# A change to a kernel

A Trainium2 kernel in Tile. Each change is traced through the code before it is run; then its result is given, and at the end why.

## The inputs

From the reference program:

~~~python
D_MODEL = 1024
BATCH = 1
SEQ = 2048
DEPTH = 1
HEAD_DIM = 64
SB_HEADS = 8
SB_WIDTH = SB_HEADS * HEAD_DIM
DIFF_HEADS = 4
DIFF_QK_WIDTH = DIFF_HEADS * 2 * HEAD_DIM
DIFF_V_DIM = 2 * HEAD_DIM
DIFF_WIDTH = DIFF_HEADS * DIFF_V_DIM
BLOCK_Q = 128
NORM_EPS = 1e-6
SPLIT_SIZES = (SB_WIDTH, SB_WIDTH, SB_WIDTH, SB_WIDTH,
               DIFF_QK_WIDTH, DIFF_QK_WIDTH, DIFF_WIDTH, DIFF_WIDTH,
               D_MODEL, D_MODEL)
IN_COLS = sum(SPLIT_SIZES)
kernel_name = "stickbreak_diffattn_gated_hybrid"
_drawn_inputs = setup_inputs
def setup_inputs(seed: int = 0) -> dict:
    key = jax.random.key(seed)
    ks = jax.random.split(key, 14)
    f32 = jnp.float32
    nrm = lambda k, shape, s: jax.random.normal(k, shape, f32) * s
    return {
        "x": nrm(ks[0], (BATCH, SEQ, D_MODEL), 1.0),
        "pre_norm_g": 1.0 + nrm(ks[1], (DEPTH, D_MODEL), 0.02),
        "w_in": nrm(ks[2], (DEPTH, D_MODEL, IN_COLS), D_MODEL ** -0.5),
        "b_gate": nrm(ks[3], (DEPTH, 2 * D_MODEL), 0.02),
        "lambda_q1": nrm(ks[4], (DEPTH, HEAD_DIM), 0.1),
        "lambda_k1": nrm(ks[5], (DEPTH, HEAD_DIM), 0.1),
        "lambda_q2": nrm(ks[6], (DEPTH, HEAD_DIM), 0.1),
        "lambda_k2": nrm(ks[7], (DEPTH, HEAD_DIM), 0.1),
        "subln_g": 1.0 + nrm(ks[8], (DEPTH, DIFF_V_DIM), 0.02),
        "w_o_sb": nrm(ks[9], (DEPTH, SB_WIDTH, D_MODEL), SB_WIDTH ** -0.5),
        "w_o_diff": nrm(ks[10], (DEPTH, DIFF_WIDTH, D_MODEL), DIFF_WIDTH ** -0.5),
        "w_out": nrm(ks[11], (DEPTH, D_MODEL, D_MODEL), D_MODEL ** -0.5),
        "post_norm_g": 1.0 + nrm(ks[12], (DEPTH, D_MODEL), 0.02),
    }
def setup_inputs(seed=0):
    import zlib
    import numpy as np
    out = dict(_drawn_inputs(seed))
    spreads = {}
    factors = {'b_gate': 8.0,
     'lambda_k1': 3.14,
     'lambda_q2': 3.304,
     'subln_g': 4.951,
     'post_norm_g': 4.086}
    for name, (base, spread) in spreads.items():
        noise = np.random.default_rng([zlib.crc32(name.encode()), seed]).standard_normal(out[name].shape)
        drawn = base * np.exp(spread * noise) if base else spread * noise
        out[name] = __import__('jax').numpy.asarray(drawn.astype(out[name].dtype))
    for name, factor in factors.items():
        out[name] = (out[name] * factor).astype(out[name].dtype)
    return out
~~~

## The kernel

This version passes the check below. Parts that the changes do not touch are left out, as marked.

~~~python
from contextlib import ExitStack
import concourse.bass as bass
import concourse.tile as tile
from concourse import mybir
from concourse.masks import make_identity
from concourse._compat import with_exitstack
F32 = mybir.dt.float32
F32R = mybir.dt.float32r
BF16 = mybir.dt.bfloat16
F16 = mybir.dt.float16
I32 = mybir.dt.int32
AF = mybir.ActivationFunctionType
ALU = mybir.AluOpType
AX = mybir.AxisListType
PSUM = bass.MemoryType.PSUM
DRAM = bass.MemoryType.DRAM
P = 128
S = 2048
DM = 1024
NC = DM // P
HALF = 1024
CH = 512
CQ = 256
# ... lines 24 to 47 stand in the diff
    nc = tc.nc
    x2, out2, w2 = x[0], out[0], w_in[0]
# ... lines 50 to 56 stand in the diff
    psP = ctx.enter_context(tc.tile_pool(name="psP", bufs=2, space=PSUM))
    ident = const.tile([P, P], F32, name="ident")
    make_identity(nc, ident)
    identb = const.tile([P, P], BF16, name="identb")
    nc.vector.tensor_copy(identb, ident)
    maskb = const.tile([P, P], BF16, name="maskb")
    nc.gpsimd.memset(maskb, 0.0)
    nc.gpsimd.affine_select(maskb, maskb, pattern=[[-1, P]], compare_op=ALU.is_gt, fill=-BIG, base=0, channel_multiplier=1)
    ones = const.tile([P, 1], F32, name="ones")
    nc.vector.memset(ones, 1.0)
    tc.cur_priority += 1000
    gpre = const.tile([P, NC], F32, name="gpre")
    bg = const.tile([P, 16], F32, name="bg")
    sg08 = const.tile([P, 1], F32, name="sg08")
    with nc.allow_non_contiguous_dma(reason="small vectors"):
        with tc.high_priority():
            nc.sync.dma_start(gpre, pre_g[0].rearrange("(c p) -> p c", p=P))
# ... lines 74 to 97 stand in the diff
    uh_dram = [dram.tile([P, S], F32R, name=f"uh_dram{i}") for i in range(8)]
    ul_dram = [dram.tile([P, S], F32R, name=f"ul_dram{i}") for i in range(8)]
    vcarry = const.tile([P, NPAIR], F32, name="vcarry")
    nc.vector.memset(vcarry, 0.0)
    def rsqrt(v, n, name):
        y = small.tile([P, 8], I32, name=f"{name}_y", tag="rs_y")[:, :n]
        t = small.tile([P, 8], F32, name=f"{name}_t", tag="rs_t")[:, :n]
        nc.vector.tensor_scalar(y, v.bitcast(I32), 1, None, ALU.logical_shift_right)
        nc.vector.tensor_scalar(y, y, -1.0, 1597463007.0, ALU.mult, ALU.add)
        yf = y.bitcast(F32)
        for _ in range(3):
            nc.vector.tensor_mul(t, yf, yf)
            nc.vector.scalar_tensor_tensor(t, t, -0.5, v, ALU.mult, ALU.mult)
            nc.vector.scalar_tensor_tensor(yf, t, 1.5, yf, ALU.add, ALU.mult)
        return yf
    class lane:
        def __init__(self, off):
            self.off = off
        def __enter__(self):
            tc.cur_priority = tc.cur_priority + self.off
        def __exit__(self, *e):
            tc.cur_priority = tc.cur_priority - self.off
    def copy(dst, src):
        nc.sync.dma_start(dst.bitcast(F32), src.bitcast(F32))
    def split_w(src, hi, lo, raw):
        nc.sync.dma_start(raw, src)
# ... lines 124 to 129 stand in the diff
        hi = wpool.tile([P, 8, P], F32R, name=f"{name}_hi", tag="w_hi")
        lo = wpool.tile([P, 8, P], F32R, name=f"{name}_lo", tag="w_lo")
        src = w2[:, col:col + P].rearrange("(c p) n -> p c n", p=P)
        for k in range(2):
            cs = slice(4 * k, 4 * k + 4)
            split_w(src[:, cs, :], hi[:, cs, :], lo[:, cs, :], wpool.tile([P, 4, P], F32, name=f"{name}_raw{k}", tag="raw"))
        return hi, lo
    def mm3(ps, w, r, cs):
# ... lines 138 to 163 stand in the diff
        rstd = rsqrt(v, 4, f"xr_{hf}_{gl}")
        for r in range(4):
            nc.vector.tensor_scalar_mul(xs[r], xs[r], rstd[:, r:r + 1])
        return xs
    def build_h(hf, gl, xs):
        hh = hpool.tile([P, NC, CH], F32R, name=f"hh_{hf}_{gl}", tag="hh")
        hl = hpool.tile([P, NC, CH], F32R, name=f"hl_{hf}_{gl}", tag="hl")
        for c in range(NC):
            pool, tag = ((psP, "pj"), (psS, "S"))[c % 2]
            ps = pool.tile([P, CH], F32, name=f"hps_{hf}_{gl}_{c}", tag=tag)
            with lane(LATER):
                for r in range(4):
# ... lines 176 to 206 stand in the diff
        for gl in range(2):
            ps = proj_ps(w, hf, gl, f"{name}_ps{gl}")
            q1s = [T([P, CH], F32R, f"{name}_1_{gl}_{hd}", "Q") for hd in range(2)]
            q2 = T([P, CH], F32R, f"{name}_2_{gl}", "Q")
            for hd in range(2):
                own, other = (slice(0, 64), slice(64, 128)) if hd == 0 else (slice(64, 128), slice(0, 64))
                q1 = q1s[hd]
                nc.scalar.activation(q1[own], ps[own], AF.Copy, scale=scale)
                if scale == 1.0:
                    nc.vector.tensor_sub(q2[own], ps[own], q1[own].bitcast(F32))
                else:
                    nc.vector.scalar_tensor_tensor(q2[own], ps[own], scale, q1[own].bitcast(F32), ALU.mult, ALU.subtract)
                copy(q1[other], q1[own])
                q[hd][gl] = (q1, q2[own])
            yield
    def proj_z(hf, gl, w, name):
        ps = proj_ps(w, hf, gl, name)
        sg = T([P, CH], F32, f"{name}_sg", "dv")
        nc.scalar.activation(sg, ps, AF.Sigmoid)
        zs = T([P, CH], F32, f"{name}_zs", "zs")
        nc.vector.tensor_mul(zs, ps, sg)
        return zs
    def side(hf):
        def z(d):
            w = load_w(OFF["df_z"] + d * P, f"zd{hf}{d}_w")
            for gl in range(2):
                t0 = hf * HALF + gl * CH
                zs = proj_z(hf, gl, w, f"zd{hf}{d}{gl}")
                nc.sync.dma_start(z_dram[d][:, t0:t0 + CH], zs)
                yield
        def g(k):
            w = load_w(OFF["g"] + k * P, f"g{hf}{k}_w")
            for gl in range(2):
                t0 = hf * HALF + gl * CH
                ps = proj_ps(w, hf, gl, f"g{hf}{k}{gl}")
                zs = T([P, CH], F32, f"g{hf}{k}{gl}_s", "zs")
                nc.scalar.activation(zs, ps, AF.Identity, bias=bg[:, k:k + 1])
                nc.sync.dma_start(g_dram[k][:, t0:t0 + CH], zs)
                yield
        return [z(d) for d in range(NDIFF)] + [g(k) for k in range(16)]
    def sb_project(p, hf):
        n = f"s{hf}{p}"
# ... lines 249 to 258 stand in the diff
                nc.scalar.activation(vt, ps, AF.Copy)
                dv = T([P, CH], F32, f"{n}dv{gl}", "dv")
                nc.vector.tensor_sub(dv[:, 0:1], vcarry[:, p:p + 1], vt[:, 0:1])
                nc.vector.tensor_sub(dv[:, 1:], vt[:, 0:CH - 1], vt[:, 1:])
                nc.vector.tensor_copy(vcarry[:, p:p + 1], vt[:, CH - 1:])
                pt = psP.tile([P, 4, P], F32, name=f"{n}vps{gl}", tag="pj")
# ... lines 265 to 280 stand in the diff
                t0 = hf * HALF + gl * CH
                zs = proj_z(hf, gl, w, f"{n}z{gl}")
                nc.sync.dma_start(zb_dram[p][:, t0:t0 + CH], zs)
                yield
        return [proj_q(st, OFF["sb_q"] + p * P, hf, 1.0, f"{n}q"), proj_k(st, OFF["sb_k"] + p * P, hf, 2 * p, f"{n}k"), v(), z()], st
    def store_u(u, idx, t0, name):
        uh = T([P, CH], F32R, f"{name}_uh", "Th")
        ul = T([P, CH], F32R, f"{name}_ul", "Tl")
        nc.scalar.activation(uh, u, AF.Copy)
        nc.vector.tensor_sub(ul, u, uh.bitcast(F32))
# ... lines 291 to 306 stand in the diff
        O = psO.tile([P, CH], F32, name=f"{n}_O", tag="O")
        prev = None
        for kc in range(G, -1, -1):
            R = [T([P, 2, CH], F32, f"{n}_R{kc}{k}", "row") for k in range(2)]
            for r in range(4):
                w = P * (r + 1) if kc == G else CH
                ww = max(w, 256)
                qs = slice(r * P, (r + 1) * P)
                ps = psS.tile([P, CH], F32, name=f"{n}_S{kc}{r}", tag="S")
                qk(ps, K, q, qs, kc * CH, ww, hd, kc != G)
                if kc == G:
                    nc.tensor.matmul(ps[:, qs], identb, maskb, start=False, stop=True)
                bg_ = T([P, 2, CH], F32, f"{n}_b{kc}{r}", "row")
                b, g = bg_[:, 0, :w], bg_[:, 1, :w]
                nc.scalar.activation(b, ps[:, :w], AF.Sigmoid, scale=SCALE)
                nc.scalar.activation(g, ps[:, :w], AF.Sigmoid, scale=-SCALE)
                init = 0.0 if kc == G else prev[r // 2][:, r % 2, 0:1]
                nc.vector.tensor_tensor_scan(R[r // 2][:, r % 2, :w][:, ::-1], g[:, ::-1], b[:, ::-1], init, ALU.mult, ALU.subtract)
            prev = R
            for j in range(4):
# ... lines 327 to 333 stand in the diff
                if m0 < c0:
                    nc.gpsimd.memset(hi[:, m0:c0].bitcast(F32), 0.0)
# ... lines 336 to 345 stand in the diff
        nc.vector.tensor_add(u[own], O[own], u[own])
    def sb_attend(p, hf, st):
        us = [T([P, CH], F32, f"u{hf}{p}{gl}", "u") for gl in range(2)]
        for hd in range(2):
            for gl in range(2):
                yield from sb_group(p, hf, hd, gl, st["K"][hd], st["V"][hd], st["Q"][hd][gl], us[gl])
        for gl in range(2):
            t0 = hf * HALF + gl * CH
            zt = load_z(zb_dram[p], t0, f"uz{hf}{p}{gl}")
            nc.vector.tensor_mul(us[gl], us[gl], zt)
            store_u(us[gl], p, t0, f"us{hf}{p}{gl}")
    def df_project(d, hf):
        n = f"d{hf}{d}"
# ... lines 359 to 369 stand in the diff
                nc.scalar.activation(vt, ps, AF.Copy)
                pt = psP.tile([P, 4, P], F32, name=f"{n}vps{gl}", tag="pj")
                with lane(LATER):
# ... lines 373 to 383 stand in the diff
        K, Q = st["K"], st["Q"]
        bm, bd = bias
        i = 8 * hf + ii
        L = P * (i + 1)
        gl, qs = ii // 4, slice((ii % 4) * P, (ii % 4 + 1) * P)
        units = [(c, min(HALF, L - c)) for c in range(0, L, HALF)]
        l2 = small.tile([P, 4], F32, name=f"{n}_l2_{ii}", tag="dl2")
        rows = [[T([P, HALF], F32, f"{n}_row{m}{k}_{ii}", "row") for k in range(len(units))] for m in range(2)]
        mxs = [small.tile([P, 8], F32, name=f"{n}_mx{m}_{ii}", tag="mx") for m in range(2)]
        ck = key_chunks(L)
        for ci, (c0, w) in enumerate(ck):
            pss = [psS.tile([P, CH], F32, name=f"{n}_S{ii}{m}{ci}", tag="S") for m in range(2)]
            for part in range(2):
                for m in range(2):
                    qk_part(part, pss[m], K[m], Q[m][gl], qs, c0, max(w, 256), m, part == 1)
            for m in range(2):
                b0 = S - P - P * i + c0
                own = P if ci == len(ck) - 1 else 0
# ... lines 402 to 407 left out
        for m in range(2):
            mx = mxs[m]
            if n_mx:
                nc.vector.tensor_reduce(mx[:, 5:6], mx[:, :n_mx], axis=AX.X, op=ALU.max)
                nc.vector.tensor_scalar(mx[:, 7:8], mx[:, 5:6], mx[:, 6:7], -1.0, ALU.max, ALU.mult)
            else:
                nc.vector.tensor_scalar(mx[:, 7:8], mx[:, 6:7], -1.0, None, ALU.mult)
        one = l1[:, ii:ii + 1]
        sums = [[one, l2[:, 0:1]]] if len(units) == 1 else [[l2[:, 2:3], l2[:, 0:1]], [l2[:, 3:4], l2[:, 1:2]]]
        for k, (c, w) in enumerate(units):
            for m in range(2):
                nc.scalar.activation(rows[m][k][:, :w], rows[m][k][:, :w], AF.Exp, bias=mxs[m][:, 7:8], accum_out=sums[k][m])
        if len(units) == 2:
            nc.vector.tensor_add(one, l2[:, 2:3], l2[:, 3:4])
            nc.vector.tensor_add(l2[:, 0:1], l2[:, 0:1], l2[:, 1:2])
# ... lines 423 to 429 stand in the diff
        V = st["V"]
        i = 8 * hf + ii
        for j0 in range(0, i, 2):
            pt = psT.tile([P, CH], F32, name=f"{n}_T{ii}{j0}", tag="T")
            edge = j0 + 1 == i
# ... lines 435 to 441 stand in the diff
                nc.gpsimd.memset(hi[:, 2 * P:3 * P].bitcast(F32), 0.0)
                nc.gpsimd.memset(lo[:, 2 * P:3 * P].bitcast(F32), 0.0)
            for cs in (slice(0, 2 * P), slice(3 * P, 4 * P)) if edge else (slice(0, CH),):
                nc.scalar.activation(hi[:, cs], pt[:, cs], AF.Copy)
# ... lines 446 to 463 stand in the diff
        for gl in range(2):
            t0 = hf * HALF + gl * CH
            O = psO.tile([P, CH], F32, name=f"{n}_O{gl}", tag="O")
            rows = []
            for ii in range(4 * gl, 4 * gl + 4):
                rows.append(df_row(d, hf, ii, st, (bm, bd), l1))
                if ii % 2:
                    df_pair(d, hf, ii, st, rows, O[:, (ii % 4 - 1) * P:(ii % 4 + 1) * P])
                    rows = []
                yield 8 * hf + ii + 1
            zt = load_z(z_dram[d], t0, f"{n}_z{gl}")
            sq = T([P, CH], F32, f"{n}_sq{gl}", "vt")
            u = T([P, CH], F32, f"{n}_u{gl}", "u")
            nc.scalar.activation(sq, O, AF.Square)
            nc.vector.scalar_tensor_tensor(u, O, sg08, zt, ALU.mult, ALU.mult)
            pq = psT.tile([P, CH], F32, name=f"{n}_UQ{gl}", tag="T")
# ... lines 480 to 483 left out
            nc.vector.tensor_scalar_mul(v, v, EPS)
            nc.vector.scalar_tensor_tensor(v, pq[:, 0:4], 1.0 / P, v, ALU.mult, ALU.add)
            rstd = rsqrt(v, 4, f"{n}_r{gl}")
            rb = T([P, 4, P], F32, f"{n}_rb{gl}", "dv")
            nc.vector.tensor_copy(rb, rstd.unsqueeze(2).to_broadcast([P, 4, P]))
            pt = psT.tile([P, CH], F32, name=f"{n}_UT{gl}", tag="T")
            for b in range(4):
                nc.tensor.transpose(pt[:, b * P:(b + 1) * P], rb[:, b, :], ident)
            nc.vector.tensor_mul(u, u, pt)
            store_u(u, 4 + d, t0, f"{n}us{gl}")
    def load_wo():
        tiles = []
        for m in range(2):
            lo = hpool.tile([P, NC, CH], F32R, name=f"wol{m}", tag="hl")
            hi = hpool.tile([P, NC, CH], F32R, name=f"woh{m}", tag="hh")
            cs = slice(m * CH, (m + 1) * CH)
            for c in range(NC):
                src = (w_o_sb, w_o_df)[c // 4][0][(c % 4) * P:(c % 4 + 1) * P, cs]
                split_w(src, hi[:, c, :], lo[:, c, :], T([P, CH], F32, f"wo_raw{m}{c}", "Q"))
            tiles.append((hi, lo))
        return tiles
    def load_wout():
        out_ = []
        for m in range(2):
# ... lines 508 to 538 stand in the diff
        for db in range(8):
            n = f"y{q}{db}"
            w = [t[:, :, (db % 4) * P:(db % 4 + 1) * P] for t in wo[db // 4]]
            ps = psP.tile([P, 2, CQ], F32, name=n, tag="pj")
            gt = T([P, 2, CQ], F32, f"{n}g", "zs")
            for br in range(2):
                nc.sync.dma_start(gt[:, br, :], g_dram[8 * br + db][:, t0:t0 + CQ])
                with lane(LATER):
                    mm3(ps[:, br, :], w, U, range(4 * br, 4 * br + 4))
            nc.scalar.activation(gt, gt, AF.Sigmoid)
            nc.vector.tensor_mul(gt, ps, gt)
            nc.gpsimd.tensor_add(gt[:, 0, :], gt[:, 0, :], gt[:, 1, :])
            nc.scalar.activation(mh[db], gt[:, 0, :], AF.Copy)
            nc.vector.tensor_sub(ml[db], gt[:, 0, :], mh[db].bitcast(F32))
        return mh, ml
    def finish(q, M, wt, pgb):
        t0 = q * CQ
        for tb in range(CQ // P):
            rs = slice(t0 + tb * P, t0 + (tb + 1) * P)
            ss = small.tile([P, 2], F32, name=f"oss{q}{tb}", tag="oss")
            xrs, ors = [], []
            for m in range(2):
                cs = slice(m * CH, (m + 1) * CH)
                xr = T([P, CH], F32, f"xr{q}{tb}{m}", "Th")
                nc.sync.dma_start(xr, x2[rs, cs])
                ps = psS.tile([P, CH], F32, name=f"o{q}{tb}{m}", tag="S")
                i = 0
                for c in range(NC):
                    for a, b in ((0, 0), (0, 1), (1, 0)):
                        nc.tensor.matmul(ps, M[a][c][:, tb * P:(tb + 1) * P], wt[m][b][c], start=i == 0, stop=i == 3 * NC - 1)
                        i += 1
                sq = T([P, CH], F32, f"osq{q}{tb}{m}", "vt")
                orow = T([P, CH], F32, f"or{q}{tb}{m}", "Tl")
                nc.scalar.activation(sq, ps, AF.Square, accum_out=ss[:, m:m + 1])
                nc.scalar.activation(orow, ps, AF.Copy)
                xrs.append(xr)
                ors.append(orow)
            v = small.tile([P, 1], F32, name=f"ov{q}{tb}", tag="ov")
            nc.vector.tensor_add(v, ss[:, 0:1], ss[:, 1:2])
            nc.vector.tensor_scalar(v, v, 1.0 / DM, EPS, ALU.mult, ALU.add)
            rstd = rsqrt(v, 1, f"orr{q}{tb}")
            for m in range(2):
                nc.vector.scalar_tensor_tensor(ors[m], ors[m], rstd, pgb[m], ALU.mult, ALU.mult)
# ... lines 582 to 645 stand in the diff
        wo = load_wo()
        M = merge(0, wo)
        wt = load_wout()
        pgb = [T([P, CH], F32, f"pgb{m}", "u") for m in range(2)]
        for m in range(2):
            nc.sync.dma_start(pgb[m], post_g[:, m * CH:(m + 1) * CH].to_broadcast((P, CH)))
        for q in range(S // CQ):
            M2 = merge(q + 1, wo) if q + 1 < S // CQ else None
            finish(q, M, wt, pgb)
            M = M2
_INS = ["x", "pre_norm_g", "w_in", "b_gate", "lambda_q1", "lambda_k1", "lambda_q2", "lambda_k2", "subln_g", "w_o_sb", "w_o_diff", "w_out", "post_norm_g"]
_OUTS = [((1, 2048, 1024), "float32")]
def kernel(**inputs):
# ... lines 659 to 665 left out
    for name in _INS:
        a = _np.ascontiguousarray(inputs[name])
        arrays[f"in_{name}_dram"] = a
        args.append(nc.dram_tensor(f"in_{name}_dram", a.shape, _mybir.dt.from_np(a.dtype), kind="ExternalInput").ap())
    for i, (shape, dtype) in enumerate(_OUTS):
        dt = _mybir.dt.from_np(_np.dtype(dtype))
        args.append(nc.dram_tensor(f"out_{i}_dram", shape, dt, kind="ExternalOutput").ap())
# ... lines 673 to 677 left out
~~~

## The check

Each version is built for the chip and then run in the instruction-level simulator with its race detector on. The run must end, and the outputs must be finite and agree with the reference within bounds. A version can fail by a data race, a semaphore race, a deadlock, NaN or inf, wrong values, a read of memory that it has not written, or a refusal by the build. The simulator fills memory that was never written with NaN and refuses most reads of bytes that still belong to an earlier tile. Tile gives a tile its slot at its first write; tiles of one tag take their slots in the order in which the code first writes them, while other ready work may be reordered; a deadlock over slots is found when the kernel is built. The race detector takes semaphore waits and drains, with what follows from them, as order. Queue order serves between TensorE's matmuls and transposes, except in the row-tile case below; on another engine it does not order a compute instruction's write after an earlier compute instruction's read, whatever the distance. It also counts as data races, when nothing orders them, two engines on one PSUM bank and 32-partition quadrant, reads included; two matmuls from different row tiles of one tiling mode into one bank and quadrant; and two Pool instructions in which different Q7 cores both read or both write the same 16 partitions, the cores being counted from each operand's start partition. A wait on an engine's compute instruction covers its earlier compute instructions. Most reads of SBUF or PSUM bytes last written under another tensor's name are refused, padding included.

## Change 1, to the kernel above

~~~diff
--- before.py
+++ after.py
@@ -24,24 +24,29 @@
 NPAIR = 4
 NDIFF = 4
 EPS = 1e-6
-LATER = 50
-LATER_AV = 200
-LEAD = 1
-SIDES = ((2, 2, 2, 2, 2, 2, 2, 6), (2, 2, 2, 2, 2, 2, 2, 6))
+LATER = 150
+LATER_AV = 50
+LEAD = -1
+AHEAD = 2
+PACE = "S"
+ORDER = ("Sqqkkvv", "Sqqkkvv", "Szzqqkkvv")
+EACH = 8
+XTAGS = (("V",) * 4, ("row",) * 4)
+SIDES = ((2, 2, 2, 2, 2, 2, 2, 6), (1, 1, 2, 2, 3, 3, 3, 5))
 SCALE = 0.125
 LAMBDA_INIT = 0.2
 SLOPES = [2.0 ** (-8.0 * (h + 1) / NDIFF) for h in range(NDIFF)]
 BIG = 1e30
 OFF = dict(sb_q=0, sb_k=512, sb_v=1024, sb_z=1536, df_q=2048, df_k=2560, df_v=3072, df_z=3584, g=4096)
 def key_chunks(L):
-    out, c = [], 0
-    while L - c > 0:
-        rest = L - c
-        w = min(CH, rest)
-        if CH < rest < CH + 256:
-            w = rest - 256
-        out.append((c, w))
-        c += w
+    out = []
+    for c in range(0, L, HALF):
+        end = min(L, c + HALF)
+        while c < end:
+            rest = end - c
+            w = rest - 256 if CH < rest < CH + 256 else min(CH, rest)
+            out.append((c, w))
+            c += w
     return out
 @with_exitstack
 def hybrid_layer(ctx: ExitStack, tc: tile.TileContext, x, pre_g, w_in, b_gate, lq1, lk1, lq2, lk2, subln_g, w_o_sb, w_o_df, w_out, post_g, out):
@@ -50,7 +55,7 @@
     const = ctx.enter_context(tc.tile_pool(name="const", bufs=1))
     dram = ctx.enter_context(tc.tile_pool(name="dram", bufs=1, space=DRAM))
     hpool = ctx.enter_context(tc.tile_pool(name="hpool", bufs=2))
-    small = ctx.enter_context(tc.tile_pool(name="small", bufs=4))
+    small = ctx.enter_context(tc.tile_pool(name="small", bufs=2))
     psS = ctx.enter_context(tc.tile_pool(name="psS", bufs=3, space=PSUM))
     psT = ctx.enter_context(tc.tile_pool(name="psT", bufs=2, space=PSUM))
     psO = ctx.enter_context(tc.tile_pool(name="psO", bufs=1, space=PSUM))
@@ -74,24 +79,11 @@
         nc.sync.dma_start(bg, b_gate[0].rearrange("(c p) -> p c", p=P))
         nc.sync.dma_start(sg08, subln_g[0].rearrange("(p o) -> p o", o=1))
     nc.vector.tensor_scalar_mul(sg08, sg08, 1.0 - LAMBDA_INIT)
-    lv = const.tile([P, 4, 64], F32, name="lv")
-    for i, a in enumerate((lq1, lk1, lq2, lk2)):
-        nc.sync.dma_start(lv[:, i, :], a.to_broadcast((P, 64)))
-    ls = const.tile([P, 8], F32, name="ls")
-    lscr = const.tile([P, 64], F32, name="lscr")
-    for i in range(2):
-        nc.vector.tensor_tensor_reduce(lscr, lv[:, 2 * i, :], lv[:, 2 * i + 1, :], scale=1.0, scalar=0.0, op0=ALU.mult, op1=ALU.add, accum_out=ls[:, i:i + 1])
-    nc.scalar.activation(ls[:, 2:4], ls[:, 0:2], AF.Sigmoid)
-    nc.scalar.activation(ls[:, 4:6], ls[:, 0:2], AF.Sigmoid, scale=-1.0)
-    nc.vector.reciprocal(ls[:, 4:6], ls[:, 4:6])
-    nc.vector.tensor_mul(ls[:, 2:4], ls[:, 2:4], ls[:, 4:6])
     neglam = const.tile([P, 1], F32, name="neglam")
-    nc.vector.tensor_sub(neglam, ls[:, 3:4], ls[:, 2:3])
-    nc.vector.tensor_scalar_add(neglam, neglam, -LAMBDA_INIT)
     tc.cur_priority -= 1000
     k_dram = [dram.tile([P, HALF], F32R, name=f"k_dram{i}") for i in range(16)]
     v_dram = [dram.tile([P, 8, P], F32R, name=f"v_dram{i}") for i in range(8)]
-    vd_dram = [dram.tile([P, 8, 2 * P], F32R, name=f"vd_dram{i}") for i in range(NDIFF)]
+    vd_dram = [dram.tile([P, 8, P], F32R, name=f"vd_dram{i}") for i in range(2 * NDIFF)]
     zb_dram = [dram.tile([P, S], F32, name=f"zb_dram{i}") for i in range(NPAIR)]
     z_dram = [dram.tile([P, S], F32, name=f"z_dram{i}") for i in range(NDIFF)]
     g_dram = [dram.tile([P, S], F32, name=f"g_dram{i}") for i in range(16)]
@@ -124,6 +116,19 @@
         nc.gpsimd.tensor_scalar(hi, raw, 1.0, 0.0, ALU.mult, ALU.add)
         nc.vector.tensor_sub(lo, raw, hi.bitcast(F32))
     early_w = {}
+    pace = {"fill": [], "att": []}
+    def mark(kind, ins):
+        if kind in PACE:
+            pace["att"].append(ins.ins)
+    def pace_products():
+        fill, att = pace["fill"], pace["att"]
+        for f in range(0, len(fill), EACH):
+            ins, seen = fill[f]
+            at = min(len(att) * f // len(fill) - AHEAD, seen - 1)
+            if at >= 0:
+                tc.add_manual_dep(ins, att[at].name, mybir.DependencyInfo(mybir.DependencyClass.NoSync, mybir.DependencyReason.DATA), reason="pace")
+        fill.clear()
+        att.clear()
     def load_w(col, name):
         if col in early_w:
             return early_w.pop(col)
@@ -138,26 +143,38 @@
         n, last = 0, 3 * len(cs) - 1
         for c in cs:
             for a, b in ((w[0], r[0]), (w[0], r[1]), (w[1], r[0])):
-                nc.tensor.matmul(ps, a[:, c, :], b[:, c, :], start=n == 0, stop=n == last)
+                pace["fill"].append((nc.tensor.matmul(ps, a[:, c, :], b[c], start=n == 0, stop=n == last).ins, len(pace["att"])))
                 n += 1
-    BUFS = {"K": 3, "V": 3, "Q": 7, "row": 8, "Th": 2, "Tl": 2, "vt": 1, "dv": 1, "zs": 2, "u": 2, "bm": 1, "bd": 1}
+    BUFS = {"K": 6, "V": 6, "Q": 8, "row": 8, "Th": 2, "Tl": 3, "vt": 1, "dv": 1, "zs": 2, "u": 2, "bm": 1, "bd": 1}
     apool = None
     def T(shape, dt, name, tag):
         return apool.tile(shape, dt, name=name, tag=tag, bufs=BUFS[tag])
+    def load_lambda():
+        lv = T([P, 4, 64], F32, "lv", "vt")
+        for i, a in enumerate((lq1, lk1, lq2, lk2)):
+            nc.sync.dma_start(lv[:, i, :], a.to_broadcast((P, 64)))
+        ls = small.tile([P, 8], F32, name="ls", tag="rs_t")
+        lscr = T([P, 64], F32, "lscr", "dv")
+        for i in range(2):
+            nc.vector.tensor_tensor_reduce(lscr, lv[:, 2 * i, :], lv[:, 2 * i + 1, :], scale=1.0, scalar=0.0, op0=ALU.mult, op1=ALU.add, accum_out=ls[:, i:i + 1])
+        nc.scalar.activation(ls[:, 2:4], ls[:, 0:2], AF.Sigmoid)
+        nc.scalar.activation(ls[:, 4:6], ls[:, 0:2], AF.Sigmoid, scale=-1.0)
+        nc.vector.reciprocal(ls[:, 4:6], ls[:, 4:6])
+        nc.vector.tensor_mul(ls[:, 2:4], ls[:, 2:4], ls[:, 4:6])
+        nc.vector.tensor_sub(neglam, ls[:, 3:4], ls[:, 2:3])
+        nc.vector.tensor_scalar_add(neglam, neglam, -LAMBDA_INIT)
     hT = {}
     def load_x(hf, gl, tags):
         t0 = hf * HALF + gl * CH
         ss = small.tile([P, 8], F32, name=f"xss_{hf}_{gl}", tag="xss")
         xs = []
         sqs = [T([P, CH], F32, f"xsq_{hf}_{gl}_{m}", ("vt", "dv")[m]) for m in range(2)]
-        for r2 in range(2):
-            xt = T([P, 2, DM], F32, f"x_{hf}_{gl}_{r2}", tags[r2])
-            for k in range(2):
-                r = 2 * r2 + k
-                nc.sync.dma_start(xt[:, k, :], x2[t0 + r * P:t0 + (r + 1) * P, :])
-                for m in range(2):
-                    nc.scalar.activation(sqs[m], xt[:, k, m * CH:(m + 1) * CH], AF.Square, accum_out=ss[:, 4 * m + r:4 * m + r + 1])
-                xs.append(xt[:, k, :])
+        for r in range(4):
+            xt = T([P, DM], F32, f"x_{hf}_{gl}_{r}", tags[r])
+            nc.sync.dma_start(xt, x2[t0 + r * P:t0 + (r + 1) * P, :])
+            for m in range(2):
+                nc.scalar.activation(sqs[m], xt[:, m * CH:(m + 1) * CH], AF.Square, accum_out=ss[:, 4 * m + r:4 * m + r + 1])
+            xs.append(xt)
         v = small.tile([P, 4], F32, name=f"xv_{hf}_{gl}", tag="xv")
         nc.vector.tensor_add(v, ss[:, 0:4], ss[:, 4:8])
         nc.vector.tensor_scalar(v, v, 1.0 / DM, EPS, ALU.mult, ALU.add)
@@ -176,31 +193,37 @@
                     nc.tensor.transpose(ps[:, r * P:(r + 1) * P], xs[r][:, c * P:(c + 1) * P], ident)
             nc.scalar.activation(hh[:, c, :], ps, AF.Copy, scale=gpre[:, c:c + 1])
             nc.vector.scalar_tensor_tensor(hl[:, c, :], ps, gpre[:, c:c + 1], hh[:, c, :].bitcast(F32), ALU.mult, ALU.subtract)
-        hT[hf, gl] = (hh, hl)
+        hT[hf, gl] = [[t[:, c, :] for c in range(NC)] for t in (hh, hl)]
     def proj_ps(w, hf, gl, name):
         ps = psP.tile([P, CH], F32, name=name, tag="pj")
         with lane(LATER):
             mm3(ps, w, hT[hf, gl], range(NC))
         return ps
+    def with_first(hf, tiles, store, tag, name):
+        out_ = []
+        for i, (t, d) in enumerate(zip(tiles, store)):
+            if hf:
+                t0 = T(list(t.shape), F32R, f"{name}{i}", tag)
+                copy(t0, d)
+                out_.append((t0, t))
+            else:
+                copy(d, t)
+                out_.append((t,))
+        return out_
     def proj_k(st, col, hf, idx, name):
         w = load_w(col, f"{name}_w")
-        ka = T([P, S], F32R, f"{name}_a", "K")
-        kb = T([P, S], F32R, f"{name}_b", "K")
-        st["K"] = ka, kb
-        if hf:
-            copy(ka[:, :HALF], k_dram[idx])
-            copy(kb[:, :HALF], k_dram[idx + 1])
+        ka = T([P, HALF], F32R, f"{name}_a", "K")
+        kb = T([P, HALF], F32R, f"{name}_b", "K")
         for gl in range(2):
             ps = proj_ps(w, hf, gl, f"{name}_ps{gl}")
-            cs = slice(hf * HALF + gl * CH, hf * HALF + (gl + 1) * CH)
+            cs = slice(gl * CH, (gl + 1) * CH)
             nc.scalar.activation(ka[0:64, cs], ps[0:64], AF.Copy)
             nc.vector.tensor_sub(ka[64:128, cs], ps[0:64], ka[0:64, cs].bitcast(F32))
             nc.scalar.activation(kb[64:128, cs], ps[64:128], AF.Copy)
             nc.vector.tensor_sub(kb[0:64, cs], ps[64:128], kb[64:128, cs].bitcast(F32))
+            if gl:
+                st["K"] = with_first(hf, (ka, kb), k_dram[idx:idx + 2], "K", f"{name}_0")
             yield
-        if not hf:
-            copy(k_dram[idx], ka[:, :HALF])
-            copy(k_dram[idx + 1], kb[:, :HALF])
     def proj_q(st, col, hf, scale, name):
         w = load_w(col, f"{name}_w")
         q = st["Q"] = [[None, None], [None, None]]
@@ -249,10 +272,7 @@
         st = {}
         def v():
             w = load_w(OFF["sb_v"] + p * P, f"{n}v_w")
-            V = st["V"] = [T([P, 16, P], F32R, f"{n}v_{hd}", "V") for hd in range(2)]
-            if hf:
-                for hd in range(2):
-                    copy(V[hd][:, 0:8, :], v_dram[2 * p + hd])
+            V = [T([P, 8, P], F32R, f"{n}v_{hd}", "V") for hd in range(2)]
             for gl in range(2):
                 ps = proj_ps(w, hf, gl, f"{n}v_ps{gl}")
                 vt = T([P, CH], F32, f"{n}vt{gl}", "vt")
@@ -265,16 +285,15 @@
                 with lane(LATER):
                     for b in range(4):
                         nc.tensor.transpose(pt[:, b, :], dv[:, b * P:(b + 1) * P], ident)
-                b0 = hf * 8 + gl * 4
+                b0 = gl * 4
                 for hd in range(2):
                     hi, lo = (slice(0, 64), slice(64, 128)) if hd == 0 else (slice(64, 128), slice(0, 64))
                     src = pt[:, :, hd * 64:(hd + 1) * 64]
                     nc.scalar.activation(V[hd][:, b0:b0 + 4, hi], src, AF.Copy)
                     nc.vector.tensor_sub(V[hd][:, b0:b0 + 4, lo], src, V[hd][:, b0:b0 + 4, hi].bitcast(F32))
+                if gl:
+                    st["V"] = with_first(hf, V, v_dram[2 * p:2 * p + 2], "V", f"{n}v0_")
                 yield
-            if not hf:
-                for hd in range(2):
-                    copy(v_dram[2 * p + hd], V[hd][:, 0:8, :])
         def z():
             w = load_w(OFF["sb_z"] + p * P, f"{n}z_w")
             for gl in range(2):
@@ -291,16 +310,16 @@
         copy(uh_dram[idx][:, t0:t0 + CH], uh)
         copy(ul_dram[idx][:, t0:t0 + CH], ul)
     def load_z(z, t0, name):
-        zt = T([P, CH], F32, name, "zs")
+        zt = T([P, CH], F32, name, "Tl")
         nc.sync.dma_start(zt, z[:, t0:t0 + CH])
         return zt
     def qk(ps, K, q, qs, c0, ww, hd, last=True):
         own = slice(64 * hd, 64 * hd + 64)
-        nc.tensor.matmul(ps[:, :ww], q[0][:, qs], K[:, c0:c0 + ww], start=True, stop=False)
-        nc.tensor.matmul(ps[:, :ww], q[1][:, qs], K[own, c0:c0 + ww], start=False, stop=last)
+        nc.tensor.matmul(ps[:, :ww], q[0][:, qs], K[c0 // HALF][:, c0 % HALF:c0 % HALF + ww], start=True, stop=False)
+        mark("S", nc.tensor.matmul(ps[:, :ww], q[1][:, qs], K[c0 // HALF][own, c0 % HALF:c0 % HALF + ww], start=False, stop=last))
     def qk_part(part, ps, K, q, qs, c0, ww, hd, last):
         own = slice(64 * hd, 64 * hd + 64) if part else slice(0, P)
-        nc.tensor.matmul(ps[:, :ww], q[part][:, qs], K[own, c0:c0 + ww], start=part == 0, stop=last)
+        mark("S", nc.tensor.matmul(ps[:, :ww], q[part][:, qs], K[c0 // HALF][own, c0 % HALF:c0 % HALF + ww], start=part == 0, stop=last))
     def sb_group(p, hf, hd, gl, K, V, q, u):
         n = f"a{hf}{p}{hd}{gl}"
         G = 2 * hf + gl
@@ -327,7 +346,7 @@
                 r0 = j if kc == G else 0
                 pt = psT.tile([P, CH], F32, name=f"{n}_T{kc}{j}", tag="T")
                 for r in range(r0, 4):
-                    nc.tensor.transpose(pt[:, r * P:(r + 1) * P], R[r // 2][:, r % 2, j * P:(j + 1) * P], ident)
+                    mark("T", nc.tensor.transpose(pt[:, r * P:(r + 1) * P], R[r // 2][:, r % 2, j * P:(j + 1) * P], ident))
                 hi = T([P, CH], F32R, f"{n}_h{kc}{j}", "Th")
                 lo = T([P, CH], F32R, f"{n}_l{kc}{j}", "Tl")
                 c0, m0 = r0 * P, min(r0 * P, 256)
@@ -336,10 +355,10 @@
                     nc.gpsimd.memset(lo[:, m0:c0].bitcast(F32), 0.0)
                 nc.scalar.activation(hi[:, c0:], pt[:, c0:], AF.Copy)
                 nc.vector.tensor_sub(lo[:, c0:], pt[:, c0:], hi[:, c0:].bitcast(F32))
-                lhs = V[:, kc * 4 + j, :]
+                lhs = V[kc // 2][:, (kc % 2) * 4 + j, :]
                 with lane(LATER_AV):
                     nc.tensor.matmul(O[:, m0:], lhs, hi[:, m0:], start=kc == G and j == 0, stop=False)
-                    nc.tensor.matmul(O[:, m0:], lhs, lo[:, m0:], start=False, stop=kc == 0 and j == 3)
+                    mark("O", nc.tensor.matmul(O[:, m0:], lhs, lo[:, m0:], start=False, stop=kc == 0 and j == 3))
             yield 0.7 if kc == G else 1
         own, other = (slice(0, 64), slice(64, 128)) if hd == 0 else (slice(64, 128), slice(0, 64))
         nc.scalar.activation(u[own], O[other], AF.Copy)
@@ -359,11 +378,7 @@
         st = {}
         def v():
             w = load_w(OFF["df_v"] + d * P, f"{n}v_w")
-            V = st["V"] = [None, None]
-            if hf:
-                V[0] = T([P, 8, 2 * P], F32R, f"{n}V0", "V")
-                copy(V[0], vd_dram[d])
-            V[hf] = T([P, 8, 2 * P], F32R, f"{n}V1", "V")
+            V = [T([P, 8, P], F32R, f"{n}v_{e}", "V") for e in range(2)]
             for gl in range(2):
                 ps = proj_ps(w, hf, gl, f"{n}v_ps{gl}")
                 vt = T([P, CH], F32, f"{n}vt{gl}", "vt")
@@ -373,11 +388,11 @@
                     for b in range(4):
                         nc.tensor.transpose(pt[:, b, :], vt[:, b * P:(b + 1) * P], ident)
                 bs = slice(gl * 4, gl * 4 + 4)
-                nc.scalar.activation(V[hf][:, bs, 0:P], pt, AF.Copy)
-                nc.vector.tensor_sub(V[hf][:, bs, P:2 * P], pt, V[hf][:, bs, 0:P].bitcast(F32))
+                nc.scalar.activation(V[0][:, bs, :], pt, AF.Copy)
+                nc.vector.tensor_sub(V[1][:, bs, :], pt, V[0][:, bs, :].bitcast(F32))
+                if gl:
+                    st["V"] = with_first(hf, V, vd_dram[2 * d:2 * d + 2], "V", f"{n}v0_")
                 yield
-            if not hf:
-                copy(vd_dram[d], V[0])
         return [proj_q(st, OFF["df_q"] + d * P, hf, SCALE, f"{n}q"), proj_k(st, OFF["df_k"] + d * P, hf, 8 + 2 * d, f"{n}k"), v()], st
     def df_row(d, hf, ii, st, bias, l1):
         n = f"f{hf}{d}"
@@ -423,7 +438,7 @@
         nc.vector.reciprocal(l2[:, 0:1], l2[:, 0:1])
         nc.vector.scalar_tensor_tensor(l2[:, 0:1], one, l2[:, 0:1], neglam, ALU.mult, ALU.mult)
         for k, (c, w) in enumerate(units):
-            nc.vector.scalar_tensor_tensor(rows[0][k][:, :w], rows[1][k][:, :w], l2[:, 0:1], rows[0][k][:, :w], ALU.mult, ALU.add)
+            nc.gpsimd.scalar_tensor_tensor(rows[0][k][:, :w], rows[1][k][:, :w], l2[:, 0:1], rows[0][k][:, :w], ALU.mult, ALU.add)
         return rows[0]
     def df_pair(d, hf, ii, st, rows, O):
         n = f"f{hf}{d}"
@@ -435,7 +450,7 @@
             for jj in range(2):
                 for b in range(2):
                     if not (edge and jj == 1 and b == 0):
-                        nc.tensor.transpose(pt[:, (2 * jj + b) * P:(2 * jj + b + 1) * P], rows[b][(j0 + jj) // 8][:, (j0 + jj) % 8 * P:((j0 + jj) % 8 + 1) * P], ident)
+                        mark("T", nc.tensor.transpose(pt[:, (2 * jj + b) * P:(2 * jj + b + 1) * P], rows[b][(j0 + jj) // 8][:, (j0 + jj) % 8 * P:((j0 + jj) % 8 + 1) * P], ident))
             hi = T([P, CH], F32R, f"{n}_h{ii}{j0}", "Th")
             lo = T([P, CH], F32R, f"{n}_l{ii}{j0}", "Tl")
             if edge:
@@ -446,18 +461,19 @@
                 nc.vector.tensor_sub(lo[:, cs], pt[:, cs], hi[:, cs].bitcast(F32))
             for jj in range(2):
                 j = j0 + jj
-                vh, vl = (V[j // 8][:, j % 8, e * P:(e + 1) * P] for e in range(2))
+                vh, vl = (V[e][j // 8][:, j % 8, :] for e in range(2))
                 ms = slice(2 * jj * P, 2 * (jj + 1) * P)
                 for e, (a, r) in enumerate(((vh, hi), (vh, lo), (vl, hi))):
-                    nc.tensor.matmul(O, a, r[:, ms], start=j == 0 and e == 0, stop=j == i and e == 2)
+                    mark("O", nc.tensor.matmul(O, a, r[:, ms], start=j == 0 and e == 0, stop=j == i and e == 2))
     def df_attend(d, hf, st):
         n = f"f{hf}{d}"
-        bm = T([P, S], F16, f"{n}_bm", "bm")
-        bd = T([P, P], F32, f"{n}_bd", "bd")
+        bm = T([P, S - P], F16, f"{n}_bm", "bm")
+        bd = T([P, P], BF16, f"{n}_bd", "bd")
         for k in range(2):
             bi = T([P, HALF], I32, f"{n}_bi{k}", "row")
             nc.gpsimd.iota(bi, pattern=[[1, HALF]], base=P - S + k * HALF, channel_multiplier=-1)
-            nc.gpsimd.tensor_scalar(bm[:, k * HALF:(k + 1) * HALF], bi, SLOPES[d], 0.0, ALU.mult, ALU.add)
+            w = HALF - k * P
+            nc.gpsimd.tensor_scalar(bm[:, k * HALF:k * HALF + w], bi[:, :w], SLOPES[d], 0.0, ALU.mult, ALU.add)
         nc.gpsimd.tensor_scalar(bd, bi[:, HALF - P:], SLOPES[d], 0.0, ALU.mult, ALU.add)
         nc.gpsimd.affine_select(bd, bd, pattern=[[-1, P]], compare_op=ALU.is_ge, fill=-BIG, base=0, channel_multiplier=1)
         l1 = small.tile([P, 8], F32, name=f"{n}_l1", tag="dl1")
@@ -508,31 +524,27 @@
             parts = [[None] * NC, [None] * NC]
             for k in range(2):
                 for e in (1, 0):
-                    if m == 0:
-                        t = T([P, 4, CH], F32R, f"wt{m}{k}{e}", "KV"[k])
-                        parts[e][4 * k:4 * k + 4] = [t[:, c, :] for c in range(4)]
-                    else:
-                        for h in range(2):
-                            t = T([P, 2, CH], F32R, f"wt{m}{k}{e}{h}", "row")
-                            parts[e][4 * k + 2 * h:4 * k + 2 * h + 2] = [t[:, c, :] for c in range(2)]
+                    for h in range(2):
+                        t = T([P, 2, CH], F32R, f"wt{m}{k}{e}{h}", ("KV"[k], "row")[m])
+                        parts[e][4 * k + 2 * h:4 * k + 2 * h + 2] = [t[:, c, :] for c in range(2)]
             for c in range(NC):
                 split_w(w_out[0][c * P:(c + 1) * P, m * CH:(m + 1) * CH], parts[0][c], parts[1][c], T([P, CH], F32, f"wt_raw{m}{c}", "Q"))
             out_.append(parts)
         return out_
     def load_u(q):
         t0 = q * CQ
-        uh = T([P, NC, CQ], F32R, f"uh{q}", "K")
-        ul = T([P, NC, CQ], F32R, f"ul{q}", "V")
-        for e in range(8):
-            copy(uh[:, e, :], uh_dram[e][:, t0:t0 + CQ])
-            copy(ul[:, e, :], ul_dram[e][:, t0:t0 + CQ])
-        return uh, ul
+        parts = []
+        for e, store in enumerate((uh_dram, ul_dram)):
+            ts_ = [T([P, 4, CQ], F32R, f"u{q}{e}{k}", "KV"[e]) for k in range(2)]
+            parts.append([ts_[c // 4][:, c % 4, :] for c in range(8)])
+            for c in range(8):
+                copy(parts[e][c], store[c][:, t0:t0 + CQ])
+        return parts
     def merge(q, wo):
         U = load_u(q)
         t0 = q * CQ
         if q % 2:
-            mh = [T([P, 2, CQ], F32R, f"mh{q}{k}", "Q") for k in range(4)]
-            ml = [T([P, 2, CQ], F32R, f"ml{q}{k}", "Q") for k in range(2)] + [T([P, 4, CQ], F32R, f"ml{q}2", "bm")]
+            mh, ml = ([T([P, 2, CQ], F32R, f"m{q}{part}{k}", "Q") for k in range(4)] for part in range(2))
         else:
             mh, ml = ([wpool.tile([P, 4, CQ], F32R, name=f"m{q}{part}{k}", tag=("w_hi", "w_lo")[part]) for k in range(2)] for part in range(2))
         mh, ml = ([t[:, c, :] for t in ts_ for c in range(t.shape[1])] for ts_ in (mh, ml))
@@ -582,64 +594,68 @@
                 nc.gpsimd.tensor_add(xrs[m], xrs[m], ors[m])
                 nc.sync.dma_start(out2[rs, m * CH:(m + 1) * CH], xrs[m])
     with tc.tile_pool(name="wpool", bufs=2, reuse_waits="tile") as wpool, tc.tile_pool(name="att", bufs=1, reuse_waits="tile") as apool:
-        xs = [load_x(0, gl, ("V", "VK"[gl])) for gl in range(2)]
+        xs = [load_x(0, gl, XTAGS[gl]) for gl in range(2)]
         for c in (OFF["sb_q"], OFF["sb_k"]):
             early_w[c] = load_w(c, f"first_w{c}")
         build_h(0, 0, xs[0])
+        tc.cur_priority += 1000
+        load_lambda()
+        tc.cur_priority -= 1000
         heads = [(hf, sb, i) for hf in range(2) for sb in (1, 0) for i in range(4)]
         project = lambda hf, sb, i: (sb_project if sb else df_project)(i, hf)
-        def run(steps):
-            for f in steps:
-                for _ in f:
-                    pass
-        def by_chunk(a, b):
-            for _ in range(2):
-                for f in (a, b):
-                    next(f)
-                    yield
-            for f in (a, b):
+        def do(f):
+            count[f] = count.get(f, 0) + 1
+            next(f)
+            if count[f] == 2:
                 next(f, None)
+        count = {}
         steps, st = project(*heads[0])
-        both = by_chunk(*steps[:2])
-        next(both), next(both)
+        for f in steps[:2]:
+            do(f)
         build_h(0, 1, xs[1])
-        run([both, *steps[2:]])
+        for f in (*steps[:2], *(f for f in steps[2:] for _ in range(2))):
+            do(f)
         sides = side(0)
         for k, (hf, sb, i) in enumerate(heads):
             nxt = heads[k + 1] if k + 1 < len(heads) else None
             turn = nxt and nxt[0] != hf
-            fill = [sides.pop(0) for _ in range(SIDES[hf][k % 8])]
-            after, st2 = [], None
+            mine = [f for f in sides[:SIDES[hf][k % 8]] for _ in range(2)]
+            del sides[:SIDES[hf][k % 8]]
+            fill, st2 = [], None
             if nxt and not turn:
                 steps, st2 = project(*nxt)
-                fill += steps if sb else steps[:1]
-                after = [] if sb else steps[1:]
+                named = dict(zip("qkvz", steps))
+                for c in ORDER[sb + nxt[1]]:
+                    n = len(mine) if c == "S" else 1 if c == "s" else 0
+                    fill += mine[:n]
+                    del mine[:n]
+                    if c in named:
+                        fill.append(named[c])
+                assert not mine
+            else:
+                fill = mine[:-4] + [mine[-4], mine[-2]] * 2
             total = 8 * hf + 4.8 if sb else sum(range(8 * hf + 1, 8 * hf + 9))
-            n_fill, done, at = 2 * len(fill), 0, 0.0
-            if turn or not nxt:
-                fill[-2:] = [by_chunk(*fill[-2:])]
+            n_fill, done, at = len(fill), 0, 0.0
             if turn:
-                x0 = load_x(1, 0, "VV")
-            def stream():
-                for f in fill:
-                    yield from f
-            fs = stream()
+                x0 = load_x(1, 0, XTAGS[0])
+            pace["fill"].clear()
             for w in (sb_attend if sb else df_attend)(i, hf, st):
                 at += w
                 while done < n_fill and done < LEAD + n_fill * at / total:
+                    do(fill[done])
                     done += 1
-                    next(fs, None)
-            for _ in fs:
-                pass
-            run(after)
+            for f in fill[done:]:
+                do(f)
+            pace_products()
             if turn:
                 assert not sides
                 build_h(1, 0, x0)
                 steps, st2 = project(*nxt)
-                both = by_chunk(*steps[:2])
-                next(both), next(both)
-                build_h(1, 1, load_x(1, 1, "KV"))
-                run([both, *steps[2:]])
+                for f in steps[:2]:
+                    do(f)
+                build_h(1, 1, load_x(1, 1, XTAGS[1]))
+                for f in (*steps[:2], *(f for f in steps[2:] for _ in range(2))):
+                    do(f)
                 sides = side(1)
             st = st2
         assert not sides
~~~

### Trace

1. Hunks in order.
 - Constants: `LATER`, `LATER_AV`, `LEAD=-1`, `PACE`, `ORDER`, `XTAGS`, `SIDES`; `key_chunks` now cuts at multiples of `HALF`.
 - `small` goes from 4 bufs to 2. The lambda code moves from `const` to `load_lambda` (tags `vt`, `dv`, `rs_t`). `vd_dram` becomes 8 tiles.
 - `mark`/`pace_products` add NoSync edges. `mm3` indexes `b[c]`. BUFS: K 6, V 6, Q 8, Tl 3.
 - `load_x` makes four [P,DM] tiles; `hT` is lists; `with_first` is new; K and V are half tiles.
 - `load_z` takes tag `Tl`. `df_row`'s last op moves to Pool. `bm` is [P,1920], `bd` is BF16.
 - Tail tiles are re-cut; the driver loop is rewritten around `do`.

2. Space. In bytes per partition:
 - hpool 4×16384=65536. wpool 2×(4096+4096+2048)=20480.
 - att: K 24576, V 24576, Q 16384, row 32768, Th 4096, Tl 6144, vt 2048, dv 2048, zs 4096, u 4096, bm 3840, bd 256, which is 124928.
 - const: 1024 for ident, identb and maskb, plus ones, gpre, bg, sg08, neglam, vcarry at 32-byte padding, 224.
 - small: rs_y, rs_t, dl2, mx, xss, xv, oss, ov, dl1 and one tag presumed in the unseen lines, 10×2×32=640.

 The sum is 212832. The Trainium skill's SBUF page gives about 208 KiB usable, 212992. The printed pools leave at most 160 bytes of that, so the fit is thin. The old sum was 211200; the cut in `small`, `bm`, `bd` and `const` pays for most of the extra Q and Tl slots.

3. Does `key_chunks` break a row? L=128 gives (0,128). L=640 gives (0,384),(384,256). L=1152 gives (0,512),(512,512),(1024,128). L=1664 gives 512, 512, 384, 256. L=2048 gives four of 512. No chunk crosses 1024.
 The new case is L=1152, where the last chunk has w=own=128, with no off-diagonal part. Old code met w==own at L=128, and `if n_mx: ... else` shows that this was foreseen. Lines 402 to 407 are left out, so how `n_mx` is counted at ci=2 is unseen. At most four maxima fit below column 5.
 The score matmul there reads `K[1024 // HALF][:, 0:256]`, in the second half tile, fully written by both `gl` trips.

4. `bm` short by P: is its end read? For off-diagonal keys b0+w-own is at most 1920-128i+128i=1920, which is the new width. The writes cover 0:1024 and 1024:1920 (`w = HALF - k * P`). For k=1 the base is -896, so `bi[:, HALF - P:]` holds j-p, at most 127 in size. That times a power of two is exact in BF16. -1e30 fits BF16 too, and `maskb` already runs `affine_select` on that dtype.

5. Halves. At hf=0 `with_first` returns `(t,)` and stores t; at hf=1 it loads t0 and returns `(t0, t)`. `k_dram[idx:idx+2]` has idx 2p or 8+2d, the same on both passes. `v_dram[2p:2p+2]` and `vd_dram[2d:2d+2]` have shape [P,8,P], matching the tiles. The consumers agree: sb uses `V[kc // 2][:, (kc % 2) * 4 + j, :]`, df uses `V[e][j // 8][:, j % 8, :]`, K uses `c0 // HALF`, `c0 % HALF`; kc*512+512 never crosses a half.
 `st["K"]` and `st["V"]` are set at gl=1, and every head's projection runs to gl=1 before its attention, since `for f in fill[done:]` drains the rest and the first head of each half is projected by `do` loops of its own.

6. Generators. Each yields twice, and `do` makes a third `next` on the second call to finish it. First trip: q, k at gl0, `build_h(0, 1)`, then q, k at gl1, v twice, z twice. For sb to sb, ORDER[2] carries `zz`; for sb to df ORDER[1], for df to df ORDER[0], neither needing z. SIDES sum to 20 in both halves, equal to 4 z plus 16 g. `z_dram` is first read at k=4, for z0, and z1..z3 follow at k=5 to 7; hf=1 takes 1+1+2 by k=2. At a turn the last two sides alternate gl0,gl0,gl1,gl1 with two weight slots, so `hT[hf,0]` is done before `build_h(1, 0)` asks for its slot.

7. Slot deadlock, K and V. At hf=1 a head holds 4 of 6; the next head's own half takes 2; its t0 copies then need head n's slots. In df hf=1, n_fill=12, and k at gl1 (index 9) is traced at at=84, before row ii=7. Its copies wait for that row's reads of K. Does row 7 need anything behind the copies? It uses psS, row, mx, dl2, Th, Tl, psT and psO, none waiting on K. Other ready work may pass the blocked DMA, so it drains. At the turn, x0 takes 4 V slots beside head 7's 2: exactly 6.

8. Q: 8 slots, 6 per head. sb hf=1, n_fill=10: q gl0 at at=7.1, q gl1 at 8.1, both inside group (hd1, gl0). Free: 2 plus q1[0][0] and q1[0][1], 4; needed 6. The last two wait for that group's end. Meanwhile a `pj` bank is held, yet sb attention uses no psP. No cycle.

9. Manual edges. `at = min(..., seen - 1)` picks an attention matmul traced before the filling one, so every edge runs forward in program order. A filling matmul held back this way holds back only work traced after it, which no earlier attention waits on. Lists are cleared per head.

10. Two `small` bufs. `mxs` takes both mx slots per row; the next row's first write waits for this row's Exp, which precedes it. xss and xv: two `load_x` calls per half, two slots. `ls` takes the third `rs_t`, after the first `rsqrt` has ended. lv takes `vt` after the xsq tiles; its lower priority can delay the v projection's `vt`, not block it for ever. `neglam` is written by `load_lambda` before any `df_row`.

11. Pool operation. `nc.gpsimd.scalar_tensor_tensor(rows[0]..., rows[1]..., l2[:, 0:1], rows[0]...)` has only F32 SBUF operands, so no PSUM rule is touched. All operands start at partition 0 with 128 rows, so each Q7 core stays within its own 16. The transposes reading `rows[0]` get Tile's semaphore. The Trainium skill does not list this operation for the engine by name, which leaves a small build risk.

12. Tail. `load_u` takes 2 K and 2 V; wt m=0 takes 4 and 4; total 6 each. wt m=1 takes 8 `row` tiles of 8. Odd merges take all 8 Q, released by `finish(q)` before the merge two later. Even ones take w_hi/w_lo, 2 each. `U` is lists matching `b[c]`. `zt` in `Tl` plus `ul` fits in 3.

13. Weighing. No certain fault stands. Residual risks are the thin space margin, the w==own chunk through unseen lines, and a slot cycle. The riskiest new access is the read of `K[1][:, 0:256]` at L=1152; it is closed by `st["K"] = with_first(...)` running only after both gl trips have written the tile. The version is expected to pass.

Verdict before the run: it passes the check (chance of passing: 75 in 100).

### Result

The version was refused by the build.

~~~text
ValueError: I-4358: Engine Pool is invalid for TensorScalarPtr instruction. Must be DVE. A scalar_tensor_tensor runs only on the Vector engine (DVE), and the compiler refuses the program. Use nc.vector.scalar_tensor_tensor
  line 690, in kernel: hybrid_layer(tc, *args)
  line 642, in hybrid_layer: for w in (sb_attend if sb else df_attend)(i, hf, st):
  line 485, in df_attend: rows.append(df_row(d, hf, ii, st, (bm, bd), l1))
  line 441, in df_row: nc.gpsimd.scalar_tensor_tensor(rows[0][k][:, :w], rows[1][k][:, :w], l2[:, 0:1], rows[0][k][:, :w], ALU.mult, ALU.add)
~~~

## Trying a fix

The build refuses a Pool instruction: "Engine Pool is invalid for TensorScalarPtr instruction. Must be DVE". Its lines 642, 485 and 441 lead from the driver loop through `df_attend` to the last statement of `df_row`. There the change replaced `nc.vector.scalar_tensor_tensor` by `nc.gpsimd.scalar_tensor_tensor`, so the first differential head, `(0, 0, 0)`, stops the build at its first row. Step 11 of the trace checked memory, dtypes and partitions, and left engine support as a small build risk; that is what failed. The repair must issue this multiply-add on the Vector engine. Splitting it would still need the per-partition scalar `l2[:, 0:1]` on Vector and an extra pass. The other printed `nc.gpsimd` calls are of kinds the passing kernel already uses.

~~~diff
--- before.py
+++ after.py
@@ -439,5 +439,5 @@
         nc.vector.scalar_tensor_tensor(l2[:, 0:1], one, l2[:, 0:1], neglam, ALU.mult, ALU.mult)
         for k, (c, w) in enumerate(units):
-            nc.gpsimd.scalar_tensor_tensor(rows[0][k][:, :w], rows[1][k][:, :w], l2[:, 0:1], rows[0][k][:, :w], ALU.mult, ALU.add)
+            nc.vector.scalar_tensor_tensor(rows[0][k][:, :w], rows[1][k][:, :w], l2[:, 0:1], rows[0][k][:, :w], ALU.mult, ALU.add)
         return rows[0]
     def df_pair(d, hf, ii, st, rows, O):
~~~

The patched call is the one the passing kernel made, on the same operands, so this refusal goes and no tile or byte is added. The refusal came while the first differential head was being traced, so everything later is still untested: the slot order of `K`, `V` and `Q`, the thin space margin, and the chunk of L=1152 that passes through unseen lines. Program order appears to clear the slots, so a pass is likelier than a second fault. Chance of passing: 77 in 100.

The patched version passed the check.

The run confirms the engine fault as the build's only obstacle: slots and space fit too, though the patched version was not run on a chip. The patch cures the fault for the check, giving up only the move of this multiply-add to Pool. "The repair must issue this multiply-add on the Vector engine" is too strong: `nc.scalar.activation` takes a per-partition `scale`, and `nc.gpsimd.tensor_add` could add. For the same reason the try is wrong that a split would still need `l2[:, 0:1]` on Vector for the multiply; only the extra pass remains, and this split was not run.

## Why change 1 failed

The deciding rule comes from the message: `scalar_tensor_tensor` runs on the Vector engine alone, whatever its operands, slots or schedule. The Trainium skill's page "VectorE: DVE Perf Modes" names that operation among the Vector engine's instructions. Before the change the line read `nc.vector.scalar_tensor_tensor`, and that choice of engine kept it legal.

On a chip. The build refuses this version, so no program exists and nothing reaches a chip.

The trace in hindsight. Step 11 stood on the right line and did not decide it. Its facts about dtype, memory and partitions settle PSUM access and the Q7 cores, while whether the engine has the instruction is a separate question. It left the engine's support at "a small build risk". Step 13 left that risk out of its list, and its "No certain fault stands" is false.

The printed kernel gave a warning: every other printed `scalar_tensor_tensor` is on `nc.vector`, and printed Pool arithmetic is `tensor_scalar` with immediates or `tensor_add`. That pattern is evidence, short of proof.

Recounted, the space sum with its one presumed tag, the chunk lists and the fill positions in steps 7 and 8 hold, with one exception. Step 8 gives `n_fill=10` for the stick-breaking heads of the second half, but head `(1, 1, 2)` has 12: its q gl0 comes at at=8.1 and its q gl1 at 9.1, after the last read of Q by group (hd1, gl0), so three slots are then free for the three tiles needed. The refused build stopped before the second half's heads; the patched version built and ran through them, so the space and slot conclusions of steps 2, 7, 8 and 12 held.

To carry over. When a change moves an instruction to another engine, check that the engine accepts that very instruction before checking its operands. A `scalar_tensor_tensor` on `nc.gpsimd` is refused by the build, though `tensor_scalar` with immediates for `ALU.mult` and `ALU.add` is accepted there.
